# A change to a kernel

A Trainium2 kernel in Tile. Each change is traced through the code before it is run; then its result is given, and at the end why.

## The inputs

From the reference program:

~~~python
D_MODEL = 1024
BATCH = 1
SEQ = 512
DEPTH = 1
ATTN_HEADS = 8
HEAD_DIM = 64
ATTN_WIDTH = ATTN_HEADS * HEAD_DIM
LRU_WIDTH = D_MODEL - ATTN_WIDTH
LRU_BLOCKS = 8
LRU_BLOCK_DIM = LRU_WIDTH // LRU_BLOCKS
MIX_WIDTH = ATTN_WIDTH + LRU_WIDTH
IN_WIDTH = 4 * ATTN_WIDTH + 2 * LRU_WIDTH
MOBA_BLOCK = 256
MOBA_TOPK = 3
QUERY_CHUNK = 8
CONV_WIDTH = 4
LRU_C = 8.0
ROPE_THETA = 10000.0
EPS = 1e-6
kernel_name = "hymba_moba_rglru_block"
_drawn_inputs = setup_inputs
def setup_inputs(seed: int = 0) -> dict:
    key = jax.random.key(seed)
    ks = jax.random.split(key, 20)
    f32 = jnp.float32
    nrm = lambda k, shape, s: jax.random.normal(k, shape, f32) * s
    u = jax.random.uniform(ks[13], (DEPTH, LRU_WIDTH), f32, 0.9, 0.999)
    a0 = u ** (1.0 / LRU_C)
    lru_lambda = jnp.log(a0) - jnp.log1p(-a0)
    return {
        "x": nrm(ks[0], (BATCH, SEQ, D_MODEL), 1.0),
        "c": nrm(ks[1], (BATCH, D_MODEL), 1.0),
        "w_mod": nrm(ks[2], (DEPTH, D_MODEL, 3 * D_MODEL), 0.5 * D_MODEL ** -0.5),
        "b_mod": nrm(ks[3], (DEPTH, 3 * D_MODEL), 0.01),
        "norm_gain": 1.0 + nrm(ks[4], (DEPTH, D_MODEL), 0.02),
        "w_in": nrm(ks[5], (DEPTH, D_MODEL, IN_WIDTH), D_MODEL ** -0.5),
        "conv_w": nrm(ks[6], (DEPTH, CONV_WIDTH, LRU_WIDTH), CONV_WIDTH ** -0.5),
        "conv_b": nrm(ks[7], (DEPTH, LRU_WIDTH), 0.01),
        "w_rgate": nrm(ks[8], (DEPTH, LRU_BLOCKS, LRU_BLOCK_DIM, LRU_BLOCK_DIM), LRU_BLOCK_DIM ** -0.5),
        "b_rgate": nrm(ks[9], (DEPTH, LRU_BLOCKS, LRU_BLOCK_DIM), 0.01),
        "w_igate": nrm(ks[10], (DEPTH, LRU_BLOCKS, LRU_BLOCK_DIM, LRU_BLOCK_DIM), LRU_BLOCK_DIM ** -0.5),
        "b_igate": nrm(ks[11], (DEPTH, LRU_BLOCKS, LRU_BLOCK_DIM), 0.01),
        "lru_lambda": lru_lambda,
        "attn_out_gain": 1.0 + nrm(ks[14], (DEPTH, ATTN_WIDTH), 0.02),
        "lru_out_gain": 1.0 + nrm(ks[15], (DEPTH, LRU_WIDTH), 0.02),
        "w_out": nrm(ks[16], (DEPTH, MIX_WIDTH, D_MODEL), MIX_WIDTH ** -0.5),
        "final_gain": 1.0 + nrm(ks[17], (D_MODEL,), 0.02),
    }
def setup_inputs(seed=0):
    import zlib
    import numpy as np
    out = dict(_drawn_inputs(seed))
    spreads = {}
    factors = {'b_mod': 6.109,
     'norm_gain': 8.0,
     'conv_b': 8.0,
     'w_rgate': 2.699,
     'b_rgate': 64.0,
     'b_igate': 64.0,
     'attn_out_gain': 34.192,
     'lru_out_gain': 32.214,
     'final_gain': 8.583}
    for name, (base, spread) in spreads.items():
        noise = np.random.default_rng([zlib.crc32(name.encode()), seed]).standard_normal(out[name].shape)
        drawn = base * np.exp(spread * noise) if base else spread * noise
        out[name] = __import__('jax').numpy.asarray(drawn.astype(out[name].dtype))
    for name, factor in factors.items():
        out[name] = (out[name] * factor).astype(out[name].dtype)
    return out
~~~

## The kernel

This version passes the check below. Parts that the changes do not touch are left out, as marked.

~~~python
from contextlib import ExitStack
import concourse.bass as bass
import concourse.tile as tile
from concourse import mybir
from concourse._compat import with_exitstack
F32 = mybir.dt.float32
F32R = mybir.dt.float32r
AF = mybir.ActivationFunctionType
OP = mybir.AluOpType
PSUM = bass.MemoryType.PSUM
S = 512
D = 1024
NT = S // 128
ND = D // 128
EPS = 1e-6
BIG = 3.0e38
LRU_C = 8.0
NFIRST = 7
CB0, CB1 = 6.5, 1.5
MOVE = 3.4
V_GAIN, V_SHIFT, V_SCALE, V_GATE = 0, 8, 16, 24
V_CW, V_CB, V_BR, V_BI, V_LAM, V_AG, V_LG = 32, 48, 52, 56, 60, 64, 68
V_C = 72
NV = 80
UNITS = ["a0", "v0", "v1", "v2", "v3", "a1", "k2", "q2", "k3", "q3", "a2", "a3", "x3", "l0", "l1", "l2", "l3"]
SHUF = [(i + 16) % 32 for i in range(32)]
class Buf:
    def __init__(self, pool, shape, dt=F32, name="b", kind=None):
        self.pool, self.shape, self.dt, self.name, self.kind = pool, shape, dt, name, kind
        self.tile, self.writer, self.readers, self.users, self.end = None, None, [], 0, 0.0
    def __getitem__(self, key):
        return self.tile[key]
class Op:
    def __init__(self, eng, cost, fn, r, w, due, table, lat, after, alt):
        self.eng, self.cost, self.fn, self.r, self.w = eng, cost, fn, r, w
        self.due, self.table, self.lat, self.after = due, table, lat, after
        self.ways = {eng: (cost, fn)}
        if alt:
            self.ways[alt[0]] = alt[1:]
        self.deps, self.outs, self.left = [], [], 0
    def ready(self, eng, own):
        return max([self.after] + [d.end + (own if d.eng == eng else d.lat) for d in self.deps])
class Plan:
    WINDOW = {"t2": 9.15, "t4": 14.0, "t8": 20.57, "ps": 5.33}
    LOAD_TABLE = 1.283
    SELF = {"PE": 0.0, "V": 0.11, "A": 0.05, "G": 0.13, "SP": 0.0}
    def __init__(self, slots, limits):
        self.ops, self.slots, self.limits = [], slots, limits
    def op(self, eng, cost, fn, r=(), w=(), due=None, table=None, lat=0.25, after=0.0, alt=None):
        o = Op(eng, cost, fn, list(r), list(w), due, table, lat, after, alt)
        deps = set()
        for b in o.r:
            if b.writer is not None:
                deps.add(b.writer)
        for b in o.w:
            if b.writer is not None:
                deps.add(b.writer)
            deps.update(b.readers)
        for b in o.r:
            b.readers.append(o)
        for b in o.w:
            b.writer, b.readers = o, []
        for b in set(o.r) | set(o.w):
            b.users += 1
        deps.discard(o)
        o.deps = list(deps)
        for d in deps:
            d.outs.append(o)
        o.left = len(deps)
        self.ops.append(o)
        return o
    def emit(self, make):
        for o in reversed(self.ops):
            t = 1e9 if o.due is None else o.due
            for c in o.outs:
                t = min(t, c.due - o.cost - o.lat - (0.6 if c.eng == "PE" and o.eng != "PE" else 0.0))
            o.due = t
        free, table, now = {"SP": 1.65}, "silu", 0.0
        heap = {p: [0.0] * n for p, n in self.slots.items()}
        count = {k: 0 for k in self.limits}
        avail = {}
        for n, o in enumerate(self.ops):
            o.n = n
            if not o.left:
                for e in o.ways:
                    avail.setdefault(e, []).append(o)
        todo = len(self.ops)
        while todo:
            best = None
            for eng, ops in avail.items():
                cands = []
                for o in ops:
                    t = max(free.get(eng, 0.6), o.ready(eng, self.SELF[eng]))
                    new = [b for b in o.w if b.tile is None and b.pool in heap]
                    ok = True
                    need = {}
                    for b in new:
                        h = heap[b.pool]
                        k = need[b.pool] = need.get(b.pool, 0) + 1
                        if len(h) < k or (b.kind and count[b.kind] >= self.limits[b.kind]):
                            ok = False
                            break
                        t = max(t, h[k - 1], o.due - self.WINDOW[b.pool])
                    if ok:
                        cands.append((t, o))
                if not cands:
                    continue
                first = min(t for t, _ in cands)
                t, o = min(((t, o) for t, o in cands if t <= first + 0.12),
                           key=lambda c: (c[1].due + (4.1 if c[1].table and c[1].table != table else 0.0), c[1].n))
                if best is None or t < best[0]:
                    best = (t, o, eng)
            if best is None:
                raise RuntimeError("no instruction can be placed: " + str({
                    e: [(o.due, [b.name for b in o.w]) for o in ops[:4]] for e, ops in avail.items()}))
            t, o, o.eng = best
            o.cost, o.fn = o.ways[o.eng]
            now = max(now, t)
            for b in o.w:
                if b.tile is None:
                    if b.pool in heap:
                        heap[b.pool].sort()
                        heap[b.pool].pop(0)
                        if b.kind:
                            count[b.kind] += 1
                    b.tile = make(b)
            end = t + o.cost
            if o.table and o.table != table:
                end += self.LOAD_TABLE
                table = o.table
            o.fn()
            free[o.eng] = o.end = end
            for e in o.ways:
                avail[e].remove(o)
            for b in set(o.r) | set(o.w):
                b.users -= 1
                b.end = max(b.end, end)
                if not b.users and b.pool in heap:
                    heap[b.pool].append(b.end + (0.2 if b.pool == 'ps' else 0.2))
                    heap[b.pool].sort()
                    if b.kind:
                        count[b.kind] -= 1
            for c in o.outs:
                c.left -= 1
                if not c.left:
                    for e in c.ways:
                        avail.setdefault(e, []).append(c)
            todo -= 1
        return now
@with_exitstack
def tile_hymba_block(ctx: ExitStack, tc: tile.TileContext, x, wss, wgt, win0, wv, winr,
                     wo, wg, vecs, fgain, consts, out):
    nc = tc.nc
    V, A, G, PE, SP = nc.vector, nc.scalar, nc.gpsimd, nc.tensor, nc.sync
    N2, N4, N8 = 41, 21, 3
    pools = {
        "fix": ctx.enter_context(tc.tile_pool(name="fix", bufs=1)),
        "t2": ctx.enter_context(tc.tile_pool(name="t2", bufs=N2)),
        "t4": ctx.enter_context(tc.tile_pool(name="t4", bufs=N4)),
        "t8": ctx.enter_context(tc.tile_pool(name="t8", bufs=N8)),
        "ps": ctx.enter_context(tc.tile_pool(name="ps", bufs=8, space=PSUM)),
        "c": ctx.enter_context(tc.tile_pool(name="c", bufs=40)),
    }
    ctx.enter_context(tc.manual_schedule())
    def make(b):
        if b.pool == "fix":
            return pools["fix"].tile(b.shape, b.dt, name=b.name)
        return pools[b.pool].tile(b.shape, b.dt, name=b.name, tag=b.pool)
    plan = Plan({"t2": N2, "t4": N4, "t8": N8, "ps": 8, "c": 40}, {"side": 6})
    plan.WINDOW = dict(plan.WINDOW, c=1e9)
    op = plan.op
    def t2(name, dt=F32):
        return Buf("t2", [128, 512], dt, name)
    def t4(name, dt=F32, shape=(128, 1024)):
        return Buf("t4", list(shape), dt, name)
    def bank(name, kind=None):
        return Buf("ps", [128, 512], F32, name, kind)
    def col(name):
        return Buf("c", [128, 2], F32, name)
    def fix(name, shape, dt=F32):
        return Buf("fix", list(shape), dt, name)
    def dv(n, ptr=0):
        return 0.075 + n / 960.0 + 0.06 * ptr
    def dv2(n, ptr=0):
        return 0.14 + n / 1920.0 + 0.06 * ptr
    def ac(n, ptr=0, acc=0):
        return 0.09 + n / 1200.0 + 0.1 * ptr + 0.1 * acc
    def acp(n, ptr=0, acc=0):
        return ac(n, ptr, acc) - 0.039
    def copy(n, dst, src, r, w, due=None, psum=False, after=0.0):
        op("A", acp(n) if psum else ac(n), lambda: A.copy(dst(), src()), r, w, due, after=after,
           alt=("V", dv(n) if psum else dv2(n), lambda: V.tensor_copy(dst(), src())))
    def pe(n, passes=1):
        return passes * n / 2250.0
    def load(dst, src, due, view=None, kb=512, after=0.0):
        op("SP", kb / (290.0 if due < -88 else 390.0), lambda: SP.dma_start(dst[:] if view is None else view(dst), src), [], [dst], due, lat=1.1, after=after)
    def mm3(ps, lh, ll, rh, rl, start, stop):
        PE.matmul(ps, lh, rh, start=start, stop=False)
        PE.matmul(ps, lh, rl, start=False, stop=False)
        PE.matmul(ps, ll, rh, start=False, stop=stop)
    def split(src, new, name, n, due=None, scale=None, behind=()):
        hi, lo = new(name + "h", F32R), new(name + "l", F32R)
        if scale is None:
            copy(n, lambda: hi[:], lambda: src[:], [src, *behind], [hi], due)
            op("V", dv(n), lambda: V.tensor_sub(lo[:], src[:], hi[:].bitcast(F32)), [src, hi], [lo], due)
        else:
            op("A", ac(n), lambda: A.activation(hi[:], src[:], AF.Copy, scale=scale), [src], [hi], due)
            op("V", dv(n), lambda: V.scalar_tensor_tensor(lo[:], src[:], scale, hi[:].bitcast(F32),
                                                          op0=OP.mult, op1=OP.subtract), [src, hi], [lo], due)
        return hi, lo
    def like(t):
        return lambda name, dt: t4(name, dt, t.shape)
    def t_first(d):
        return 15.0 + 4.79 * d
    T_REST, STEP = 53.6, 0.94
    def t_step(n):
        return T_REST + STEP * n
    T_OUT = t_step(8 * len(UNITS))
    xt = [t4(f"x{t}") for t in range(NT)]
    vec, ident, cst = fix("vec", [128, NV]), fix("ident", [128, 128]), fix("cst", [128, 1536])
    load(vec, vecs, -100, kb=72)
    load(xt[0], x[0:128, :], -99)
    load(xt[1], x[128:256, :], -97)
    load(ident, consts[:, 1536:1664], -98, kb=64)
    load(xt[2], x[256:384, :], -96)
    load(xt[3], x[384:512, :], -95)
    ws, w0 = {}, {}
    for d in range(ND):
        if d == 0:
            ws[d] = [[t2(f"ws0{j}{n}") for n in range(2)] for j in range(2)]
            for j in (1, 0):
                for n in range(2):
                    load(ws[d][j][n], wss[d][:, j, n * 512:(n + 1) * 512], -93 - j + 0.2 * n, kb=256)
        elif d < 4:
            ws[d] = [t4(f"ws{d}{j}") for j in range(2)]
            for j in (1, 0):
                load(ws[d][j], wss[d][:, j], -90 + 3 * (d - 1) - j)
        else:
            b = Buf("t8", [128, 2, 1024], F32, f"ws{d}")
            load(b, wss[d], t_first(d) - 9, kb=1024)
            ws[d] = [b, b]
        w0[d] = t4(f"w0_{d}", F32, (128, 128 * NFIRST))
        load(w0[d], win0[d], t_first(d) - 8.9 if d >= 4 else -92 + 3 * d, kb=448)
    load(cst, consts[:, 0:1536], t_first(8) - 7, kb=768)
    epsc, ones, junk, ccol = fix("epsc", [128, 1]), fix("ones", [128, 1]), fix("junk", [128, 1]), fix("ccol", [128, ND])
    op("V", 0.1, lambda: V.memset(epsc[:], EPS), [], [epsc], 0)
    op("V", 0.1, lambda: V.memset(ones[:], 1.0), [], [ones], 0)
    op("A", 0.1, lambda: A.activation(ccol[:], vec[:, V_C:V_C + ND], AF.Silu), [vec], [ccol], -5, "silu")
    op("A", 0.1, lambda: A.activation(junk[:], epsc[:], AF.Sqrt), [epsc, ccol], [junk], -4, "sqrt")
    cb = t4("cb")
    for half in range(2):
        ps = bank("cp")
        s = slice(half * 512, (half + 1) * 512)
        def spread(ps=ps, half=half):
            for j in range(4):
                PE.transpose(ps[:, j * 128:(j + 1) * 128], ccol[:, half * 4 + j:half * 4 + j + 1].to_broadcast([128, 128]),
                             ident[:])
        op("PE", 0.85, spread, [ccol, ident], [ps], 2)
        copy(512, lambda s=s: cb[:, s], lambda ps=ps: ps[:], [ps], [cb], CB0 + CB1 * half, True)
    scr = [t4("scr0"), t4("scr1")]
    xps = [bank(f"xp{d}") for d in range(ND - 1)]
    for t in range(NT):
        ss = col("ss")
        if t < 1:
            op("V", dv(1024), lambda t=t, ss=ss: V.scalar_tensor_tensor(
                scr[0][:], xt[t][:], 1.0, xt[t][:], op0=OP.mult, op1=OP.mult, accum_out=ss[:, 0:1]),
               [xt[t]], [scr[0], ss], 4 + t)
        else:
            op("A", ac(1024, 0, 1), lambda t=t, ss=ss: A.activation(
                scr[1][:], xt[t][:], AF.Square, accum_out=ss[:, 0:1]), [xt[t]], [scr[1], ss], 4 + t, after=0.0)
        op("A", 0.2, lambda ss=ss: A.activation(ss[:, 1:2], ss[:, 0:1], AF.Sqrt, bias=epsc[:], scale=1.0 / D),
           [ss, epsc], [ss], 4 + t, "sqrt")
        op("V", 0.1, lambda ss=ss: V.reciprocal(ss[:, 0:1], ss[:, 1:2]), [ss], [ss], 4 + t)
        if t == NT - 1:
            op("A", ac(1024, 1), lambda t=t, ss=ss: A.activation(xt[t][:], xt[t][:], AF.Copy, scale=ss[:, 0:1]),
               [ss, xt[t]], [xt[t]], 4 + t)
        else:
            op("V", dv2(1024, 1), lambda t=t, ss=ss: V.tensor_scalar(xt[t][:], xt[t][:], ss[:, 0:1], None, op0=OP.mult),
               [ss, xt[t]], [xt[t]], 4 + t)
        for d in range(ND - 1):
            op("PE", 0.2, lambda t=t, d=d: PE.transpose(xps[d][:, t * 128:(t + 1) * 128], xt[t][:, d * 128:(d + 1) * 128],
                                                        ident[:]), [xt[t], ident], [xps[d]], 5 + t + 1.0 * d)
    h = [t2(f"h{d}") for d in range(ND)]
    hh = [t2(f"h{d}h", F32R) for d in range(ND)]
    hl = [t2(f"h{d}l", F32R) for d in range(ND)]
    acc = [bank(f"acc{j}") for j in range(NFIRST)]
    op("V", 0.1, lambda: V.tensor_scalar(vec[:, V_SCALE:V_SCALE + ND], vec[:, V_SCALE:V_SCALE + ND], 1.0, None,
                                         op0=OP.add), [vec], [vec], -3)
    gcols = []
    def part(d, j):
        return ws[d][j][:, j] if d >= 4 else ws[d][j][:]
    for d in range(ND):
        sc = col("sc") if d else fix("sc0", [128, 4])
        g = col("g")
        gcols.append(g)
        for j in (1, 0):
            if d == 0:
                for n in range(2):
                    op("V", dv(512), lambda j=j, n=n, sc=sc: V.scalar_tensor_tensor(
                        ws[0][j][n][:], ws[0][j][n][:], 1.0, cb[:, n * 512:(n + 1) * 512], op0=OP.mult, op1=OP.mult,
                        accum_out=sc[:, 2 * n + j:2 * n + j + 1]), [ws[0][j][n], cb], [ws[0][j][n], sc])
                op("V", 0.07, lambda j=j, sc=sc: V.tensor_add(sc[:, j:j + 1], sc[:, j:j + 1], sc[:, 2 + j:3 + j]), [sc], [sc])
                continue
            op("V", dv(1024), lambda d=d, j=j, sc=sc: V.scalar_tensor_tensor(
                part(d, j), part(d, j), 1.0, cb[:], op0=OP.mult, op1=OP.mult, accum_out=sc[:, j:j + 1]),
               [ws[d][j], cb], [ws[d][j], sc], None, after=13.12 if d == 1 else 0.0)
        op("V", 0.2, lambda d=d, sc=sc, g=g: V.tensor_scalar(
            g[:, 1:2], sc[:, 1:2], vec[:, V_SCALE + d:V_SCALE + d + 1], vec[:, V_GAIN + d:V_GAIN + d + 1],
            op0=OP.add, op1=OP.mult), [sc, vec], [g])
        op("V", 0.1, lambda d=d, sc=sc, g=g: V.tensor_add(
            g[:, 0:1], sc[:, 0:1], vec[:, V_SHIFT + d:V_SHIFT + d + 1]), [sc, vec], [g])
    for d in range(ND):
        g = gcols[d]
        src = xps[0] if d == 0 else h[d]
        if 0 < d < ND - 1:
            copy(512, lambda d=d: h[d][:], lambda d=d: xps[d][:], [xps[d]], [h[d]], t_first(0) + 0.4 * d, True,
                 after=t_first(0) - 0.2 if d > 1 else 0.0)
        elif d == ND - 1:
            xp = bank("xp7")
            def tr7(xp=xp):
                for t in range(NT):
                    PE.transpose(xp[:, t * 128:(t + 1) * 128], xt[t][:, D - 128:], ident[:])
            op("PE", 0.5, tr7, xt + [ident], [xp], t_first(3))
            copy(512, lambda: h[ND - 1][:], lambda xp=xp: xp[:], [xp], [h[ND - 1]], psum=True)
        for o in (hh[d], h[d]):
            op("A", ac(512, 2), lambda o=o, src=src, g=g: A.activation(
                o[:], src[:], AF.Identity, bias=g[:, 0:1], scale=g[:, 1:2]), [src, g], [o])
        op("V", dv(512), lambda d=d: V.tensor_sub(hl[d][:], h[d][:], hh[d][:].bitcast(F32)),
           [h[d], hh[d]], [hl[d]])
        wh, wl = split(w0[d], like(w0[d]), f"w0{d}", 128 * NFIRST, behind=[] if d else [g])
        for n, (a, b) in enumerate(((wh, hh[d]), (wl, hh[d]), (wh, hl[d]))):
            for j in range(NFIRST):
                op("PE", pe(512), lambda a=a, b=b, j=j, first=(d == 0 and n == 0), last=(d == ND - 1 and n == 2):
                   PE.matmul(acc[j][:], a[:, j * 128:(j + 1) * 128], b[:], start=first, stop=last),
                   [a, b], [acc[j]], t_first(d) + 0.62 * n + 0.21 * j)
    sp8, spt = fix("sp8", [128, 3, 4]), fix("spt", [128, 4, 4])
    lam = lambda: vec[:, V_LAM:V_LAM + 4]
    e_, s_, p_, q_ = (lambda i=i: spt[:, i] for i in range(4))
    def sp(eng, fn, due=None, table=None):
        op(eng, 0.2 if eng == "G" else 0.1, fn, [vec, spt], [spt], T_REST + 10, table, after=T_REST - 4)
    sp("G", lambda: G.tensor_scalar(p_(), lam(), -1.0, None, op0=OP.mult), t_first(3))
    sp("V", lambda: V.tensor_tensor(q_(), p_(), lam(), op=OP.min), t_first(4))
    sp("A", lambda: A.activation(e_(), q_(), AF.Exp), T_REST + 4, "exp")
    sp("G", lambda: G.tensor_scalar(s_(), e_(), 2.0, None, op0=OP.add))
    sp("V", lambda: V.reciprocal(s_(), s_()))
    sp("G", lambda: G.tensor_tensor(s_(), s_(), e_(), op=OP.mult))
    sp("G", lambda: G.tensor_tensor(q_(), s_(), s_(), op=OP.mult))
    sp("G", lambda: G.tensor_scalar(e_(), q_(), 1.0 / 17, 1.0 / 15, op0=OP.mult, op1=OP.add))
    for n in (13, 11, 9, 7, 5, 3, 1):
        sp("G", lambda: G.tensor_tensor(e_(), e_(), q_(), op=OP.mult))
        sp("G", lambda n=n: G.tensor_scalar(e_(), e_(), 1.0 / n, None, op0=OP.add))
    sp("G", lambda: G.tensor_tensor(e_(), e_(), s_(), op=OP.mult))
    sp("G", lambda: G.tensor_scalar(p_(), p_(), 0.0, None, op0=OP.max))
    sp("G", lambda: G.tensor_scalar(e_(), e_(), 2.0, None, op0=OP.mult))
    sp("G", lambda: G.tensor_tensor(s_(), e_(), p_(), op=OP.add))
    for i, k in enumerate((LRU_C, -LRU_C, -2 * LRU_C)):
        op("G", 0.19, lambda i=i, k=k: G.tensor_scalar(sp8[:, i], s_(), k, None, op0=OP.mult), [spt], [sp8], T_REST + 20)
    QK = {}
    def rope(ps, name, scale, due):
        sh, a = t2("sh"), t2("ra")
        op("V", dv(512), lambda: V.stream_shuffle(sh[:], ps[:], SHUF), [ps], [sh], due)
        op("V", dv(512), lambda: V.tensor_mul(a[:], ps[:], cst[:, 0:512]), [ps, cst], [a], due + 0.1)
        op("V", dv(512), lambda: V.tensor_mul(sh[:], sh[:], cst[:, 512:1024]), [sh, cst], [sh], due + 0.8)
        op("V", dv(512), lambda: V.tensor_add(a[:], a[:], sh[:]), [a, sh], [a])
        hl = parts(a, name, scale)
        QK[name] = stack(hl, name) if name[0] == "q" else (stack(hl, name + "h", 0), stack(hl, name + "l", 1))
    def parts(src, name, scale=None):
        hl = t4(f"{name}hl", F32R, (128, 2, 512))
        sc = 1.0 if scale is None else scale
        op("A", ac(512), lambda: A.activation(hl[:, 0], src[:], AF.Copy, scale=sc), [src], [hl],
           alt=("V", dv2(512, 1), lambda: V.tensor_scalar(hl[:, 0], src[:], sc, None, op0=OP.mult)))
        op("V", dv(512, 1), lambda: V.scalar_tensor_tensor(hl[:, 1], src[:], sc, hl[:, 0].bitcast(F32),
                                                           op0=OP.mult, op1=OP.subtract), [src, hl], [hl])
        return hl
    def stack(hl, name, part=None):
        st = t4(f"{name}s", F32R, (128, 2, 512))
        for s in range(2):
            def move(s=s):
                rows = hl[64 * s:64 * s + 64].bitcast(F32)
                if part is not None:
                    rows = rows[:, part:part + 1].to_broadcast([64, 2, 512])
                SP.dma_start(st[:, s].bitcast(F32), rows)
            op("SP", 0.74, move, [hl], [st], None, lat=MOVE)
        return st
    XC, REC, wgs = {}, {}, {}
    def conv(ps, ch, due, gate_due):
        xl, xc = t2("xl"), t2("xc")
        copy(512, lambda: xl[:], lambda: ps[:], [ps], [xl], due, True)
        w = lambda k: vec[:, V_CW + 4 * ch + k:V_CW + 4 * ch + k + 1]
        op("A", ac(512, 2), lambda: A.activation(xc[:], xl[:], AF.Identity, bias=vec[:, V_CB + ch:V_CB + ch + 1],
                                                 scale=w(3)), [xl, vec], [xc])
        for k in (2, 1, 0):
            s = 3 - k
            op("V", dv(512, 1), lambda k=k, s=s: V.scalar_tensor_tensor(
                xc[:, s:], xl[:, :S - s], w(k), xc[:, s:], op0=OP.mult, op1=OP.add), [xl, xc, vec], [xc])
        hi, lo = split(xc, t2, f"xc{ch}", 512)
        ri = []
        for j, base in ((0, V_BR), (1, V_BI)):
# ... lines 399 to 406 left out
        op("V", dv(512), lambda: V.tensor_mul(i[:], i[:], xc[:]), [i, xc], [i], gate_due + 8)
# ... lines 408 to 414 left out
        op("V", dv(512), lambda: V.scalar_tensor_tensor(th[:], e2[:], 1.0, th[:], op0=OP.add, op1=OP.mult),
           [e2, th], [th], gate_due + 15)
        REC[ch] = (r, i, th)
    def recur(ch, due):
        a, i, th = REC[ch]
        op("A", ac(512), lambda: A.activation(th[:], th[:], AF.Sqrt), [th], [th], due, "sqrt")
        op("V", dv(512), lambda: V.tensor_mul(i[:], i[:], th[:]), [i, th], [i], due + 3)
        op("V", dv(1024), lambda: V.tensor_tensor_scan(th[:], a[:], i[:], 0.0, op0=OP.mult, op1=OP.add),
           [a, i, th], [th], due + 4)
        REC[ch] = th
    gcol, grow = fix("gcol", [128, 8]), fix("grow", [128, 1024])
    def gate_col(j, due):
        w = t4("wgt")
        load(w, wgt[j], due - 6)
        op("V", dv(1024), lambda: V.scalar_tensor_tensor(w[:], w[:], 1.0, cb[:], op0=OP.mult, op1=OP.mult,
                                                         accum_out=gcol[:, j:j + 1]), [w, cb], [w, gcol], due)
        op("V", 0.1, lambda: V.tensor_add(gcol[:, j:j + 1], gcol[:, j:j + 1], vec[:, V_GATE + j:V_GATE + j + 1]),
           [gcol, vec], [gcol], due)
    def gate_row(half, due):
        ps = bank("gr", "side")
        def tr():
            for j in range(4):
                PE.transpose(ps[:, j * 128:(j + 1) * 128],
                             gcol[:, half * 4 + j:half * 4 + j + 1].to_broadcast([128, 128]), ident[:])
        op("PE", 0.5, tr, [gcol, ident], [ps], due)
        copy(512, lambda: grow[:, half * 512:(half + 1) * 512], lambda: ps[:], [ps], [grow], None, True)
    PT, Y, sqsum = {}, {}, {}
    ATT, SZ = {}, {}
# ... lines 443 to 447 left out
        ps = [bank("sc", "side") for _ in range(2)]
        def scores():
            for s in range(2):
                for part in range(2):
                    PE.matmul(ps[s][:, :n], q[:, s, m], ks[part][:, s, :n], start=part == 0, stop=part == 1)
# ... lines 453 to 456 left out
            op("V", dv(n) + 0.085, lambda s=s, z=z: V.tensor_tensor_reduce(
                out=z[:, :n], in0=ps[s][:, :n], in1=cst[:, 1536 - n:1536], op0=OP.add, op1=OP.min, scale=1.0, scalar=BIG,
                accum_out=mn[s][:, 0:1]), [ps[s], cst], [z, mn[s]])
# ... lines 460 to 467 left out
            op("V", dv2(n, 1), lambda s=s, z=z: V.tensor_scalar(z[:, :n], z[:, :n], rs[:, s:s + 1], None, op0=OP.mult),
               [z, rs], [z], alt=("A", ac(n, 1), lambda s=s, z=z: A.activation(
                   z[:, :n], z[:, :n], AF.Copy, scale=rs[:, s:s + 1])))
# ... lines 471 to 474 left out
            def av():
                for k in range(4):
                    for s in range(2):
                        PE.matmul(ps2[64 * s:64 * s + 64, k * 128:], vt[k][:, (2 * p + s) * 64:(2 * p + s + 1) * 64],
                                  pts[s][:, k, k * 128:], start=(k == 0), stop=(k == 3))
            op("PE", 2.2, av, pts + vt, [ps2], due + 7.62)
            ATT[p] = ps2
    def transposed(z, pt, i, n, m, due):
        tp = bank("tp", "side")
        def tr():
            for k in range(i + 1):
                PE.transpose(tp[:, k * 128:(k + 1) * 128], z[:, k * 128:(k + 1) * 128], ident[:])
        op("PE", 0.111 * (i + 1), tr, [z, ident], [tp], due + 5.71)
        copy(n, lambda: pt[:, 0:i + 1, m], lambda: tp[:, :n].rearrange("p (k q) -> p k q", q=128), [tp], [pt], None, True)
    def branch_out(br, p, src, sz, due):
        sq, y = t2("sq"), t2("y")
        op("A", ac(512), lambda: A.activation(sq[:], src[:], AF.Square), [src], [sq], due,
           alt=("V", dv(512), lambda: V.tensor_mul(sq[:], src[:], src[:])) if br == "l" else None)
# ... lines 493 to 496 left out
            op("V", dv(512), lambda: V.tensor_add(acc_[:], acc_[:], sq[:]), [acc_, sq], [acc_], due + 6)
        base = (V_AG if br == "a" else V_LG) + p
        op("V", dv(512, 1), lambda: V.scalar_tensor_tensor(
            y[:], src[:], vec[:, base:base + 1], sz[:], op0=OP.mult, op1=OP.mult), [src, vec, sz], [y], due)
        Y[br, p] = split(y, t2, f"y{br}{p}", 512, due + 0.57)
    def silu(ps, due):
        z = t2("sz")
        op("A", acp(512), lambda: A.activation(z[:], ps[:], AF.Silu), [ps], [z], due, "silu")
        return z
# ... lines 506 to 510 left out
        t0 = t_step(8 * u)
        ps = bank("pj")
# ... lines 513 to 553 left out
    done = 0
    def attend_until(t):
        nonlocal done
        while done < 16 and t_att[done] < t and f"q{att[done][0]}" in QK:
            attend(*att[done], t_att[done])
            p = att[done][0]
            if p in ATT and p in SZ and ("a", p) not in Y:
                branch_out("a", p, ATT[p], SZ[p], t_att[done] + 11)
            done += 1
    for u, name in enumerate(UNITS):
        kind, idx = name[0], int(name[1])
        t1 = t_step(8 * (u + 1))
        ps = unit(u)
# ... lines 567 to 582 left out
    load(fg, bass.AP(tensor=fgain.tensor, offset=fgain.offset, ap=[[0, 128], [1, D]]), T_OUT)
# ... lines 584 to 587 left out
    def branch_rms(br, due):
        ps, r = bank("ss"), fix(f"rb{br}", [128, 4])
        def dots():
            for t in range(NT):
                PE.matmul(ps[:, t:t + 1], sqsum[br][:, t * 128:(t + 1) * 128], ones[:], start=True, stop=True)
        op("PE", 0.9, dots, [sqsum[br], ones], [ps], due)
        op("A", 0.2, lambda: A.activation(r[:], ps[:, 0:4], AF.Sqrt, bias=epsc[:], scale=1.0 / 512), [ps, epsc], [r],
           None, "sqrt")
        op("V", 0.1, lambda: V.reciprocal(r[:], r[:]), [r], [r])
        rb[br] = r
# ... lines 598 to 600 left out
    for g in range(4):
        br, half = "al"[g // 2], g % 2
        s = slice(half * 512, (half + 1) * 512)
        t0 = T_OUT + g * 10.4
# ... lines 605 to 610 left out
            op("V", dv(1024), lambda w=w, s=s: V.tensor_mul(
                w[:], w[:], grow[:, None, s].to_broadcast([128, 2, 512])), [w, grow], [w], t0 - 7 + 2 * j)
            wos.append(split(w, like(w), f"wo{g}{j}", 1024, t0 - 5 + 2 * j))
        for t in range(NT):
            m = slice(t * 128, (t + 1) * 128)
            cuts = (0, 256, 512) if g == 3 and t == NT - 1 else (0, 512)
            for n, (lo, up) in enumerate(zip(cuts, cuts[1:])):
# ... lines 618 to 627 left out
                op("V", dv(w, 1), lambda t=t, ps=ps, c0=c0, c1=c1, br=br: V.scalar_tensor_tensor(
                    res[t][:, c0:c1], ps[:, :c1 - c0], rb[br][:, t:t + 1], res[t][:, c0:c1], op0=OP.mult, op1=OP.add),
                   [ps, rb[br], res[t]] + ([ssq[t - 1]] if n else []), [res[t]], t1)
# ... lines 631 to 634 left out
                    op("V", dv(w, 1), lambda t=t, c0=c0, c1=c1, o=o, q=q: V.scalar_tensor_tensor(
                        o[:, :c1 - c0], res[t][:, c0:c1], 1.0, res[t][:, c0:c1], op0=OP.mult, op1=OP.mult,
                        accum_out=ssq[t][:, q:q + 1]), [res[t]], [ssq[t], o], t1 + 0.2)
# ... lines 638 to 641 left out
                    op("V", 0.1, lambda t=t: V.tensor_scalar(
                        ssq[t][:, 0:1], ssq[t][:, 0:1], 1.0 / D, EPS, op0=OP.mult, op1=OP.add), [ssq[t]], [ssq[t]], t1 + 4)
                    op("V", dv(512), lambda t=t: V.tensor_mul(outa[t][:], res[t][:, 0:512], fg[:, 0:512]),
                       [res[t], fg], [outa[t]], t1 + 5)
                elif c1 < D:
                    op("V", 0.1, lambda t=t, q=q: V.scalar_tensor_tensor(
                        ssq[t][:, 0:1], ssq[t][:, q:q + 1], 1.0 / D, ssq[t][:, 0:1], op0=OP.mult, op1=OP.add),
                       [ssq[t]], [ssq[t]], t1 + 0.6)
                else:
# ... lines 651 to 656 left out
                    for e in range(0, 512, step):
# ... lines 658 to 661 left out
                        op("V", dv(step, 1), lambda t=t, sa=sa, sb=sb: V.scalar_tensor_tensor(
                            outb[t][:, sa], res[t][:, sb], ssq[t][:, 3:4], fg[:, sb], op0=OP.mult, op1=OP.mult),
                           [res[t], ssq[t], fg], [outb[t]], t1 + 1.5)
                        if t == NT - 1 and e:
                            op("A", 0.1, lambda t=t, sa=sa: A.dma_start(out[t * 128:(t + 1) * 128, sa], outa[t][:, sa]),
                               [outa[t]], [], t1 + 2)
                        else:
                            op("SP", step / 700, lambda t=t, sa=sa: SP.dma_start(
                                out[t * 128:(t + 1) * 128, sa], outa[t][:, sa]), [outa[t]], [], t1 + 2)
                        op("SP", step / 700, lambda t=t, sa=sa, sb=sb: SP.dma_start(
                            out[t * 128:(t + 1) * 128, sb], outb[t][:, sa]), [outb[t]], [], t1 + 2)
    plan.emit(make)
def _columns():
    half = [list(range(0, 16)) + list(range(32, 48)), list(range(16, 32)) + list(range(48, 64))]
    head = half[0] + half[1]
    qk = lambda base, p: [base + (2 * p + s) * 64 + j for s in range(2) for j in head]
    blk = lambda base, j: list(range(base + j * 128, base + (j + 1) * 128))
    q = [qk(0, p) for p in range(4)]
    k = [qk(512, p) for p in range(4)]
    za = [blk(1536, j) for j in range(4)]
    xl = [blk(2048, j) for j in range(4)]
    zl = [blk(2560, j) for j in range(4)]
    first = q[0] + k[0] + q[1] + k[1] + xl[0] + xl[1] + xl[2]
    by = dict(k2=k[2], q2=q[2], k3=k[3], q3=q[3], x3=xl[3], **{f"a{j}": za[j] for j in range(4)},
              **{f"l{j}": zl[j] for j in range(4)})
    rest = [by[n] for n in UNITS if n[0] != "v"]
    return head, first, rest
def kernel(**inputs):
    import numpy as np
    import concourse.bacc as _bacc
    from concourse.bass_utils import run_bass_kernel_spmd as _run
    c_ = np.ascontiguousarray
    f = np.float32
    w = {n: np.asarray(a) for n, a in inputs.items()}
    head, first, rest = _columns()
    w_mod = w["w_mod"][0].T.reshape(3, 8, 128, 1024)
    wss = c_(np.stack([w_mod[0], w_mod[1]], axis=2))
    w_in = w["w_in"][0]
    wv = c_(w_in[:, 1024:1536].reshape(4, 2, 128, 512).transpose(0, 2, 1, 3))
    winr = np.stack([w_in[:, cols].reshape(8, 128, 128).transpose(1, 0, 2) for cols in rest])
    wg = np.zeros((128, 8, 128), f)
    for ch in range(4):
        for j, name in enumerate(("w_rgate", "w_igate")):
            for s in range(2):
                b = slice(64 * s, 64 * s + 64)
                wg[b, 2 * ch + j, b] = w[name][0, 2 * ch + s]
    rows = [w["norm_gain"].reshape(8, 128), w["b_mod"].reshape(24, 128),
            w["conv_w"][0].reshape(4, 4, 128).transpose(1, 0, 2).reshape(16, 128),
            w["conv_b"].reshape(4, 128), w["b_rgate"].reshape(4, 128), w["b_igate"].reshape(4, 128),
            w["lru_lambda"].reshape(4, 128), w["attn_out_gain"].reshape(4, 128),
            w["lru_out_gain"].reshape(4, 128), w["c"].reshape(8, 128)]
    vecs = c_(np.concatenate(rows).T)
    pos = np.arange(S, dtype=np.float64)
    inv = 10000.0 ** (-np.arange(0, 64, 2) / 64)
    ang = pos[None, :] * inv[:, None]
    ch = np.array(head * 2)
    sign = np.where(ch < 32, f(-1), f(1))[:, None]
    tab = np.zeros((128, 1664), f)
    tab[:, 0:512] = np.cos(ang)[ch % 32]
    tab[:, 512:1024] = np.sin(ang)[ch % 32] * sign
    tri = np.arange(128)
    tab[:, 1408:1536] = np.where(tri[None, :] > tri[:, None], f(BIG), f(0))
    tab[:, 1536:1664] = np.eye(128, dtype=f)
    arrays = dict(
        x=c_(w["x"][0]), wss=wss, wgt=c_(w_mod[2]),
        win0=c_(w_in[:, first].reshape(8, 128, 128 * NFIRST)), wv=wv, winr=c_(winr),
        wo=c_(w["w_out"][0].reshape(2, 2, 2, 128, 2, 512).transpose(0, 4, 1, 3, 2, 5).reshape(8, 128, 2, 512)), wg=wg, vecs=vecs,
        fgain=c_(w["final_gain"].reshape(1, 1024)), consts=tab)
    nc = _bacc.Bacc("TRN2", target_bir_lowering=False, num_devices=1)
    ins, args = {}, []
    for n, a in arrays.items():
        ins[f"in_{n}_dram"] = a
        args.append(nc.dram_tensor(f"in_{n}_dram", a.shape, mybir.dt.from_np(a.dtype), kind="ExternalInput").ap())
    args.append(nc.dram_tensor("out_0_dram", (S, D), F32, kind="ExternalOutput").ap())
    with tile.TileContext(nc) as tc:
        tile_hymba_block(tc, *args)
    r = _run(nc, [ins], core_ids=[0])
    return r.results[0]["out_0_dram"].reshape(1, S, D)
~~~

## The check

Each version is built for the chip and then run in the instruction-level simulator with its race detector on. The run must end, and the outputs must be finite and agree with the reference within bounds. A version can fail by a data race, a semaphore race, a deadlock, NaN or inf, wrong values, a read of memory that it has not written, or a refusal by the build. The simulator fills memory that was never written with NaN and refuses most reads of bytes that still belong to an earlier tile. Tile gives a tile its slot at its first write; tiles of one tag take their slots in the order in which the code first writes them, while other ready work may be reordered; a deadlock over slots is found when the kernel is built.

## Change 1, to the kernel above

~~~diff
--- before.py
+++ after.py
@@ -5,6 +5,7 @@
 from concourse._compat import with_exitstack
 F32 = mybir.dt.float32
 F32R = mybir.dt.float32r
+BF16 = mybir.dt.bfloat16
 AF = mybir.ActivationFunctionType
 OP = mybir.AluOpType
 PSUM = bass.MemoryType.PSUM
@@ -16,7 +17,7 @@
 BIG = 3.0e38
 LRU_C = 8.0
 NFIRST = 7
-CB0, CB1 = 6.5, 1.5
+NWARM = 34
 MOVE = 3.4
 V_GAIN, V_SHIFT, V_SCALE, V_GATE = 0, 8, 16, 24
 V_CW, V_CB, V_BR, V_BI, V_LAM, V_AG, V_LG = 32, 48, 52, 56, 60, 64, 68
@@ -75,7 +76,7 @@
             for c in o.outs:
                 t = min(t, c.due - o.cost - o.lat - (0.6 if c.eng == "PE" and o.eng != "PE" else 0.0))
             o.due = t
-        free, table, now = {"SP": 1.65}, "silu", 0.0
+        free, table, now = {"SP": 1.15}, None, 0.0
         heap = {p: [0.0] * n for p, n in self.slots.items()}
         count = {k: 0 for k in self.limits}
         avail = {}
@@ -117,7 +118,7 @@
             o.cost, o.fn = o.ways[o.eng]
             now = max(now, t)
             for b in o.w:
-                if b.tile is None:
+                if b.tile is None and b.pool != "view":
                     if b.pool in heap:
                         heap[b.pool].sort()
                         heap[b.pool].pop(0)
@@ -192,8 +193,8 @@
            alt=("V", dv(n) if psum else dv2(n), lambda: V.tensor_copy(dst(), src())))
     def pe(n, passes=1):
         return passes * n / 2250.0
-    def load(dst, src, due, view=None, kb=512, after=0.0):
-        op("SP", kb / (290.0 if due < -88 else 390.0), lambda: SP.dma_start(dst[:] if view is None else view(dst), src), [], [dst], due, lat=1.1, after=after)
+    def load(dst, src, due, kb=512, queue=SP):
+        op("SP", kb / 390.0, lambda: queue.dma_start(dst[:], src), [], [dst], due, lat=1.1)
     def mm3(ps, lh, ll, rh, rl, start, stop):
         PE.matmul(ps, lh, rh, start=start, stop=False)
         PE.matmul(ps, lh, rl, start=False, stop=False)
@@ -211,41 +212,45 @@
     def like(t):
         return lambda name, dt: t4(name, dt, t.shape)
     def t_first(d):
-        return 15.0 + 4.79 * d
-    T_REST, STEP = 53.6, 0.94
+        return T_FIRST + 4.79 * d
+    T_FIRST, T_REST, STEP = 11.6, 50.0, 0.94
     def t_step(n):
         return T_REST + STEP * n
     T_OUT = t_step(8 * len(UNITS))
     xt = [t4(f"x{t}") for t in range(NT)]
     vec, ident, cst = fix("vec", [128, NV]), fix("ident", [128, 128]), fix("cst", [128, 1536])
-    load(vec, vecs, -100, kb=72)
+    load(vec, vecs, -100, kb=40)
     load(xt[0], x[0:128, :], -99)
-    load(xt[1], x[128:256, :], -97)
-    load(ident, consts[:, 1536:1664], -98, kb=64)
-    load(xt[2], x[256:384, :], -96)
-    load(xt[3], x[384:512, :], -95)
+    load(xt[1], x[128:256, :], -98, queue=A)
     ws, w0 = {}, {}
     for d in range(ND):
-        if d == 0:
-            ws[d] = [[t2(f"ws0{j}{n}") for n in range(2)] for j in range(2)]
-            for j in (1, 0):
-                for n in range(2):
-                    load(ws[d][j][n], wss[d][:, j, n * 512:(n + 1) * 512], -93 - j + 0.2 * n, kb=256)
-        elif d < 4:
+        w0[d] = t4(f"w0_{d}", F32, (128, 128 * NFIRST))
+        if d < 4:
             ws[d] = [t4(f"ws{d}{j}") for j in range(2)]
             for j in (1, 0):
-                load(ws[d][j], wss[d][:, j], -90 + 3 * (d - 1) - j)
+                load(ws[d][j], wss[d][:, j], -90 + 3 * (d - 1) - j if d else -97 + (1 - j))
         else:
             b = Buf("t8", [128, 2, 1024], F32, f"ws{d}")
             load(b, wss[d], t_first(d) - 9, kb=1024)
             ws[d] = [b, b]
-        w0[d] = t4(f"w0_{d}", F32, (128, 128 * NFIRST))
-        load(w0[d], win0[d], t_first(d) - 8.9 if d >= 4 else -92 + 3 * d, kb=448)
+        load(w0[d], win0[d], t_first(d) - 8.9 if d >= 4 else -92 + 3 * d if d else -95, kb=448)
+        if d == 0:
+            for t in (2, 3):
+                load(xt[t], x[t * 128:(t + 1) * 128, :], -96 + t)
     load(cst, consts[:, 0:1536], t_first(8) - 7, kb=768)
+    op("G", 0.3, lambda: G.memset(ident[:], 1.0), [], [ident], -10)
+    op("G", 0.6, lambda: G.affine_select(out=ident[:], in_=ident[:], compare_op=OP.is_equal, fill=0.0, base=0,
+                                         pattern=[[-1, 128]], channel_multiplier=1), [ident], [ident], -10)
+    warm, spare = t2("warm", BF16), bank("spare")
+    op("V", 0.3, lambda: V.memset(warm[:], 1.0), [], [warm], -10)
+    for n in range(NWARM):
+        op("PE", 0.32 if n < 11 else 0.235, lambda: PE.matmul(spare[:], warm[:, 0:128], warm[:], start=True, stop=True),
+           [warm], [spare], 8.0 + 0.05 * n)
     epsc, ones, junk, ccol = fix("epsc", [128, 1]), fix("ones", [128, 1]), fix("junk", [128, 1]), fix("ccol", [128, ND])
-    op("V", 0.1, lambda: V.memset(epsc[:], EPS), [], [epsc], 0)
+    op("V", 0.1, lambda: V.memset(epsc[:], EPS), [], [epsc], -20)
     op("V", 0.1, lambda: V.memset(ones[:], 1.0), [], [ones], 0)
-    op("A", 0.1, lambda: A.activation(ccol[:], vec[:, V_C:V_C + ND], AF.Silu), [vec], [ccol], -5, "silu")
+    op("A", 0.1, lambda: A.activation(junk[:], epsc[:], AF.Silu), [epsc], [junk], -6, "silu")
+    op("A", 0.1, lambda: A.activation(ccol[:], vec[:, V_C:V_C + ND], AF.Silu), [vec, junk], [ccol], -5, "silu")
     op("A", 0.1, lambda: A.activation(junk[:], epsc[:], AF.Sqrt), [epsc, ccol], [junk], -4, "sqrt")
     cb = t4("cb")
     for half in range(2):
@@ -255,84 +260,80 @@
             for j in range(4):
                 PE.transpose(ps[:, j * 128:(j + 1) * 128], ccol[:, half * 4 + j:half * 4 + j + 1].to_broadcast([128, 128]),
                              ident[:])
-        op("PE", 0.85, spread, [ccol, ident], [ps], 2)
-        copy(512, lambda s=s: cb[:, s], lambda ps=ps: ps[:], [ps], [cb], CB0 + CB1 * half, True)
+        op("PE", 0.6, spread, [ccol, ident], [ps], 2)
+        copy(512, lambda s=s: cb[:, s], lambda ps=ps: ps[:], [ps], [cb], 4.5 + 0.5 * half, True)
+    xs = [Buf("t2", [128, 128], F32, f"xs{t}") for t in range(NT)]
+    xdue = (5.5, 6.5, 11.0, 12.5)
     scr = [t4("scr0"), t4("scr1")]
-    xps = [bank(f"xp{d}") for d in range(ND - 1)]
     for t in range(NT):
-        ss = col("ss")
-        if t < 1:
-            op("V", dv(1024), lambda t=t, ss=ss: V.scalar_tensor_tensor(
-                scr[0][:], xt[t][:], 1.0, xt[t][:], op0=OP.mult, op1=OP.mult, accum_out=ss[:, 0:1]),
-               [xt[t]], [scr[0], ss], 4 + t)
-        else:
-            op("A", ac(1024, 0, 1), lambda t=t, ss=ss: A.activation(
-                scr[1][:], xt[t][:], AF.Square, accum_out=ss[:, 0:1]), [xt[t]], [scr[1], ss], 4 + t, after=0.0)
+        ss, due = col("ss"), xdue[t]
+        op("A", ac(1024, 0, 1), lambda t=t, ss=ss: A.activation(
+            scr[t % 2][:], xt[t][:], AF.Square, accum_out=ss[:, 0:1]), [xt[t]], [scr[t % 2], ss], due,
+           alt=("V", dv(1024), lambda t=t, ss=ss: V.scalar_tensor_tensor(
+               scr[t % 2][:], xt[t][:], 1.0, xt[t][:], op0=OP.mult, op1=OP.mult, accum_out=ss[:, 0:1])) if t else None)
         op("A", 0.2, lambda ss=ss: A.activation(ss[:, 1:2], ss[:, 0:1], AF.Sqrt, bias=epsc[:], scale=1.0 / D),
-           [ss, epsc], [ss], 4 + t, "sqrt")
-        op("V", 0.1, lambda ss=ss: V.reciprocal(ss[:, 0:1], ss[:, 1:2]), [ss], [ss], 4 + t)
-        if t == NT - 1:
-            op("A", ac(1024, 1), lambda t=t, ss=ss: A.activation(xt[t][:], xt[t][:], AF.Copy, scale=ss[:, 0:1]),
-               [ss, xt[t]], [xt[t]], 4 + t)
-        else:
-            op("V", dv2(1024, 1), lambda t=t, ss=ss: V.tensor_scalar(xt[t][:], xt[t][:], ss[:, 0:1], None, op0=OP.mult),
-               [ss, xt[t]], [xt[t]], 4 + t)
-        for d in range(ND - 1):
-            op("PE", 0.2, lambda t=t, d=d: PE.transpose(xps[d][:, t * 128:(t + 1) * 128], xt[t][:, d * 128:(d + 1) * 128],
-                                                        ident[:]), [xt[t], ident], [xps[d]], 5 + t + 1.0 * d)
+           [ss, epsc], [ss], due + 0.2, "sqrt")
+        op("V", 0.1, lambda ss=ss: V.reciprocal(ss[:, 0:1], ss[:, 1:2]), [ss], [ss], due + 0.3)
+        for dst, cut, late in ((xs[t], slice(0, 128), 0.4), (xt[t], slice(128, D), 2.5)):
+            o = (lambda d_, c_: d_[:] if d_ in xs else d_[:, c_])
+            n = cut.stop - cut.start
+            op("A", ac(n, 1), lambda t=t, ss=ss, dst=dst, cut=cut, o=o: A.activation(
+                o(dst, cut), xt[t][:, cut], AF.Copy, scale=ss[:, 0:1]), [ss, xt[t]], [dst], due + late,
+               alt=("V", dv2(n, 1), lambda t=t, ss=ss, dst=dst, cut=cut, o=o: V.tensor_scalar(
+                   o(dst, cut), xt[t][:, cut], ss[:, 0:1], None, op0=OP.mult)))
     h = [t2(f"h{d}") for d in range(ND)]
     hh = [t2(f"h{d}h", F32R) for d in range(ND)]
     hl = [t2(f"h{d}l", F32R) for d in range(ND)]
     acc = [bank(f"acc{j}") for j in range(NFIRST)]
     op("V", 0.1, lambda: V.tensor_scalar(vec[:, V_SCALE:V_SCALE + ND], vec[:, V_SCALE:V_SCALE + ND], 1.0, None,
                                          op0=OP.add), [vec], [vec], -3)
-    gcols = []
     def part(d, j):
         return ws[d][j][:, j] if d >= 4 else ws[d][j][:]
-    for d in range(ND):
-        sc = col("sc") if d else fix("sc0", [128, 4])
-        g = col("g")
-        gcols.append(g)
+    def gain(d):
+        sc, g = col("sc"), col("g")
         for j in (1, 0):
-            if d == 0:
-                for n in range(2):
-                    op("V", dv(512), lambda j=j, n=n, sc=sc: V.scalar_tensor_tensor(
-                        ws[0][j][n][:], ws[0][j][n][:], 1.0, cb[:, n * 512:(n + 1) * 512], op0=OP.mult, op1=OP.mult,
-                        accum_out=sc[:, 2 * n + j:2 * n + j + 1]), [ws[0][j][n], cb], [ws[0][j][n], sc])
-                op("V", 0.07, lambda j=j, sc=sc: V.tensor_add(sc[:, j:j + 1], sc[:, j:j + 1], sc[:, 2 + j:3 + j]), [sc], [sc])
-                continue
-            op("V", dv(1024), lambda d=d, j=j, sc=sc: V.scalar_tensor_tensor(
+            op("V", dv(1024), lambda: V.scalar_tensor_tensor(
                 part(d, j), part(d, j), 1.0, cb[:], op0=OP.mult, op1=OP.mult, accum_out=sc[:, j:j + 1]),
-               [ws[d][j], cb], [ws[d][j], sc], None, after=13.12 if d == 1 else 0.0)
-        op("V", 0.2, lambda d=d, sc=sc, g=g: V.tensor_scalar(
+               [ws[d][j], cb], [ws[d][j], sc])
+        op("V", 0.2, lambda: V.tensor_scalar(
             g[:, 1:2], sc[:, 1:2], vec[:, V_SCALE + d:V_SCALE + d + 1], vec[:, V_GAIN + d:V_GAIN + d + 1],
             op0=OP.add, op1=OP.mult), [sc, vec], [g])
-        op("V", 0.1, lambda d=d, sc=sc, g=g: V.tensor_add(
-            g[:, 0:1], sc[:, 0:1], vec[:, V_SHIFT + d:V_SHIFT + d + 1]), [sc, vec], [g])
-    for d in range(ND):
-        g = gcols[d]
-        src = xps[0] if d == 0 else h[d]
-        if 0 < d < ND - 1:
-            copy(512, lambda d=d: h[d][:], lambda d=d: xps[d][:], [xps[d]], [h[d]], t_first(0) + 0.4 * d, True,
-                 after=t_first(0) - 0.2 if d > 1 else 0.0)
-        elif d == ND - 1:
-            xp = bank("xp7")
-            def tr7(xp=xp):
-                for t in range(NT):
-                    PE.transpose(xp[:, t * 128:(t + 1) * 128], xt[t][:, D - 128:], ident[:])
-            op("PE", 0.5, tr7, xt + [ident], [xp], t_first(3))
-            copy(512, lambda: h[ND - 1][:], lambda xp=xp: xp[:], [xp], [h[ND - 1]], psum=True)
+        op("V", 0.1, lambda: V.tensor_add(g[:, 0:1], sc[:, 0:1], vec[:, V_SHIFT + d:V_SHIFT + d + 1]), [sc, vec], [g])
+        return g
+    def rows_turned(d, t0, t1):
+        xp = bank(f"xp{d}")
+        def turn():
+            for t in range(t0, t1):
+                PE.transpose(xp[:, t * 128:(t + 1) * 128], xs[t][:] if d == 0 else xt[t][:, d * 128:(d + 1) * 128], ident[:])
+        op("PE", 0.11 * (t1 - t0), turn, (xs if d == 0 else xt)[t0:t1] + [ident], [xp], t_first(d) - 1.3 + (0 if t1 == NT else -2))
+        return xp
+    def modulated(d, xp, g, c, done):
+        n = c.stop - c.start
         for o in (hh[d], h[d]):
-            op("A", ac(512, 2), lambda o=o, src=src, g=g: A.activation(
-                o[:], src[:], AF.Identity, bias=g[:, 0:1], scale=g[:, 1:2]), [src, g], [o])
-        op("V", dv(512), lambda d=d: V.tensor_sub(hl[d][:], h[d][:], hh[d][:].bitcast(F32)),
-           [h[d], hh[d]], [hl[d]])
-        wh, wl = split(w0[d], like(w0[d]), f"w0{d}", 128 * NFIRST, behind=[] if d else [g])
-        for n, (a, b) in enumerate(((wh, hh[d]), (wl, hh[d]), (wh, hl[d]))):
+            op("A", acp(n, 2), lambda o=o: A.activation(
+                o[:, c], xp[:, c], AF.Identity, bias=g[:, 0:1], scale=g[:, 1:2]), [xp, g], [o] + ([done[0]] if o is hh[d] else []))
+        op("V", dv(n), lambda: V.tensor_sub(hl[d][:, c], h[d][:, c], hh[d][:, c].bitcast(F32)),
+           [h[d], done[0]], [hl[d], done[1]])
+    def accumulate(d, w, hp, c, due):
+        n = (c.stop - c.start) / 512
+        for i, (a, b, k) in enumerate(((0, 0, hh), (1, 0, hh), (0, 1, hl))):
             for j in range(NFIRST):
-                op("PE", pe(512), lambda a=a, b=b, j=j, first=(d == 0 and n == 0), last=(d == ND - 1 and n == 2):
-                   PE.matmul(acc[j][:], a[:, j * 128:(j + 1) * 128], b[:], start=first, stop=last),
-                   [a, b], [acc[j]], t_first(d) + 0.62 * n + 0.21 * j)
+                op("PE", pe(512 * n), lambda a=a, k=k, j=j, first=(d == 0 and i == 0), last=(d == ND - 1 and i == 2):
+                   PE.matmul(acc[j][:, c], w[a][:, j * 128:(j + 1) * 128], k[d][:, c], start=first, stop=last),
+                   [w[a], hp[b]], [acc[j]], due + (0.62 * i + 0.21 * j) * n)
+    g = gain(0)
+    w = split(w0[0], like(w0[0]), "w00", 128 * NFIRST)
+    for half in range(2):
+        c = slice(256 * half, 256 * half + 256)
+        xp = rows_turned(0, 2 * half, 2 * half + 2)
+        done = [Buf("view", None), Buf("view", None)]
+        modulated(0, xp, g, c, done)
+        accumulate(0, w, done, c, t_first(0) - 1.4 + 3.8 * half)
+    for d in range(1, ND):
+        g, xp = gain(d), rows_turned(d, 0, NT)
+        modulated(d, xp, g, slice(0, 512), (hh[d], hl[d]))
+        w = split(w0[d], like(w0[d]), f"w0{d}", 128 * NFIRST)
+        accumulate(d, w, (hh[d], hl[d]), slice(0, 512), t_first(d))
     sp8, spt = fix("sp8", [128, 3, 4]), fix("spt", [128, 4, 4])
     lam = lambda: vec[:, V_LAM:V_LAM + 4]
     e_, s_, p_, q_ = (lambda i=i: spt[:, i] for i in range(4))
@@ -716,12 +717,11 @@
     ang = pos[None, :] * inv[:, None]
     ch = np.array(head * 2)
     sign = np.where(ch < 32, f(-1), f(1))[:, None]
-    tab = np.zeros((128, 1664), f)
+    tab = np.zeros((128, 1536), f)
     tab[:, 0:512] = np.cos(ang)[ch % 32]
     tab[:, 512:1024] = np.sin(ang)[ch % 32] * sign
     tri = np.arange(128)
     tab[:, 1408:1536] = np.where(tri[None, :] > tri[:, None], f(BIG), f(0))
-    tab[:, 1536:1664] = np.eye(128, dtype=f)
     arrays = dict(
         x=c_(w["x"][0]), wss=wss, wgt=c_(w_mod[2]),
         win0=c_(w_in[:, first].reshape(8, 128, 128 * NFIRST)), wv=wv, winr=c_(winr),
~~~

### Trace

1. The diff, hunk by hunk.
- Adds `BF16` and `NWARM`, removes `CB0, CB1`.
- `emit`: SP starts at 1.15, the starting table is `None`, and a Buf of pool "view" gets no tile.
- `load` loses `view` and `after` and gains `queue`.
- `T_FIRST`, `T_REST` and `STEP` are restated. The `ident` load goes, `xt[1]` moves to the A queue, and `ws[0]` becomes two t4 tiles.
- `ident` is built on GpSimd. 34 warm matmuls run from t2 tile `warm` into PSUM tile `spare`.
- `junk` gets a Silu before `ccol`.
- x: new t2 tiles `xs` (128 wide), and `xt[t]` is scaled only in columns 128 to 1023. The seven `xps` banks go.
- `gain(d)`, `rows_turned`, `modulated` and `accumulate` replace the d loops. d = 0 runs in two halves of 256 columns.
- `tab` shrinks to 1536 columns.

2. Emission and "view". `done = [Buf("view", None), Buf("view", None)]` has no tile. Is it ever indexed? `modulated` puts `done[0]` and `done[1]` only in the read and write lists, and the lambdas index `hh[d]`, `h[d]` and `hl[d]`. `emit`, the heap accesses ask `b.pool in heap`, and "view" is not a key. The marker orders the first half's subtract and matmuls behind its activation. Nothing closes badly here.

3. `ident`. Who writes it now? `G.memset(ident[:], 1.0)`, then `affine_select` with value p - i, `is_equal`, fill 0.0: ones stay where p equals i. Both touch SBUF, so the GpSimd ban on PSUM is not met. Each `PE.transpose` lists `ident` as read, so the plan places it after the select. `load(cst, consts[:, 0:1536], ...)` matches the 1536 columns of `tab`.

4. Warm matmuls. `warm` is written whole by `V.memset` before the first; the output is [128, 512] fp32, one bank of 2048 bytes, and each matmul carries `start=True, stop=True`. Nothing reads `spare`. Early banks are `spare`, two `cp`, `xp0` and then seven `acc`. `spare` and `cp` finish without `acc`, and an `xp` bank is freed by the activations, which do not need `acc` either. The printed lines show no circular wait.

5. x. `xs[t]` takes `xt[t][:, 0:128]` times the reciprocal; the second op scales `xt[t][:, 128:D]` in place. `rows_turned` uses `xs[t][:]` at d = 0 and `xt[t][:, d * 128:(d + 1) * 128]` for d = 1 to 7, columns 128 to 1023. Every column read is scaled once. The lambdas bind `dst`, `cut` and `o` as defaults, and `d_ in xs` compares Buf objects by identity. Closed.

6. `gain(d)`. The old line was `lambda d=d, j=j, sc=sc: V.scalar_tensor_tensor(`; the new one is `lambda: V.scalar_tensor_tensor(part(d, j), part(d, j), 1.0, cb[:], ..., accum_out=sc[:, j:j + 1])`. When is `j` read? `plan.op` only stores the function; `o.fn()` runs in `emit`, long after `gain` returned. `j` is a local of `gain`, and `for j in (1, 0)` leaves it at 0. `d` and `sc` are fixed per call, so only `j` is late.
- Trip d = 0: the op recorded for j = 1 runs as `part(0, 0)` with `accum_out=sc[:, 0:1]`. The op recorded for j = 0 runs the same instruction, on data already multiplied by `cb` once.
- Trip d = 4: `ws[4][0][:, 0]` twice, `sc[:, 0:1]` twice. Trip d = 7 is the same.
So `sc[:, 1:2]` has no writer in any trip.

7. Could the first lambda meet an absent tile and stop the build? It needs `ws[0][0].tile`. Load dues are -97 for `ws[0][1]` and -96 for `ws[0][0]`, adjacent on SP. The op recorded for j = 1 waits for the first load's end plus 1.1 and also for `cb`, while the second load starts at the first one's end. Dues for d = 1 are -91 and -90, adjacent too, and from d = 4 both entries are one Buf. As far as the printed costs show, the tile exists, so no Python error precedes the run.

8. Who reads `sc[:, 1:2]`? `V.tensor_scalar(g[:, 1:2], sc[:, 1:2], vec[...], vec[...], op0=OP.add, op1=OP.mult)`. `sc` is `col("sc")`, a tile of pool "c" with 40 slots. The printed users so far are four `ss`, eight `sc` and eight `g`, 20 in all, so these slots are fresh and nothing earlier filled them. The simulator has NaN there. NaN plus a number, times a number, is NaN, so `g[:, 1:2]` is NaN on all 128 partitions.

9. Following it on: `A.activation(o[:, c], xp[:, c], AF.Identity, bias=g[:, 0:1], scale=g[:, 1:2])` computes scale times input plus bias, so `hh[0]` and `h[0]` are NaN. `accumulate` feeds that into all seven `acc` banks. No order of the queues gives column 1 a writer.

10. `accumulate` at d = 0. Half 0 writes `acc[j][:, 0:256]`: `first` is true at i = 0, then i = 1 and i = 2 add. Half 1 then issues `start=True` into `acc[j][:, 256:512]` of the same bank. The Trainium skill (PSUM) says such a matmul clears the written-bits of the whole 2 KiB bank on the quadrants it writes, not only of its own columns. The plan chains writes of `acc[j]`, so half 0 is complete before. At d = 1, `start=False` over 0:512 finds the bits of columns 0 to 255 clear and overwrites them; d = 0's sum for the first 256 rows of the sequence is lost. This is a second fault, which the NaN hides.

11. Remaining places. `hh[0]` and `hl[0]` are read through `done`, so the plan counts fewer users of them. The t2 tiles named in the changed part are 24 of `h`, `hh`, `hl`, four `xs` and `warm`, 29 of 41, so an early count does not fill the pool. `xt[1]` on the A queue: the Trainium skill (DMA) states that issuing engines give no completion order; readers list `xt[1]` and Tile makes the semaphores. The bodies of `unit`, `conv` and `attend` are partly left out, and any use of `load`'s dropped arguments there is unseen.

12. Weighing. The unwritten `sc[:, 1:2]` is certain on every schedule and is met at the first `gain`, before any `acc` matmul; the cleared written-bits come later. Since never-written memory is NaN rather than refused, the expected appearance is a NaN in `g[:, 1:2]` that spreads to the output. Its root is a read of unwritten bytes, so G is the near alternative. The forecast is failure by NaN.

Verdict before the run: it produces NaN or inf (chance of passing: 3 in 100).

### Result

The version read memory that it had not written, or went out of bounds.

~~~text
RuntimeError: Attempt to read data for sbuf tensor sc_157 (id: 26) accessed memory that's uninitialized
~~~

## Trying a fix

Steps 6 to 8 found this. `sc_157` is one `sc` of `gain`, 157 and 26 only identify it, and the uninitialized bytes are `sc[:, 1:2]`. The lambda must bind `j`. Step 10's second `start=True` needs a cure in the same patch.

~~~diff
--- before.py
+++ after.py
@@ -293,5 +293,5 @@
         sc, g = col("sc"), col("g")
         for j in (1, 0):
-            op("V", dv(1024), lambda: V.scalar_tensor_tensor(
+            op("V", dv(1024), lambda j=j: V.scalar_tensor_tensor(
                 part(d, j), part(d, j), 1.0, cb[:], op0=OP.mult, op1=OP.mult, accum_out=sc[:, j:j + 1]),
                [ws[d][j], cb], [ws[d][j], sc])
@@ -319,5 +319,5 @@
         for i, (a, b, k) in enumerate(((0, 0, hh), (1, 0, hh), (0, 1, hl))):
             for j in range(NFIRST):
-                op("PE", pe(512 * n), lambda a=a, k=k, j=j, first=(d == 0 and i == 0), last=(d == ND - 1 and i == 2):
+                op("PE", pe(512 * n), lambda a=a, k=k, j=j, first=(d == 0 and i == 0 and c.start == 0), last=(d == ND - 1 and i == 2):
                    PE.matmul(acc[j][:, c], w[a][:, j * 128:(j + 1) * 128], k[d][:, c], start=first, stop=last),
                    [w[a], hp[b]], [acc[j]], due + (0.62 * i + 0.21 * j) * n)
~~~

Each recorded op now writes its own column of `sc`, so both are filled before `g`. Half 0 alone clears the bits of each `acc` bank; half 1 finds columns 256 to 511 clear, overwrites them, and d = 1 adds everywhere. No tile, cost or due changes, so the emission order stays. The remaining risk is early release of `hh[0]` and `hl[0]` in the plan's count, or a fault in lines left out. Chance of passing: 84 in 100.

The patched version passed the check.

The message is gone and the outputs agree with the reference; the patched version was not run on a chip. The patch cures both faults by the code, adds no order and gives up nothing of the change: both halves of 256 columns stay. The two hunks were run together, so the run does not show what the `c.start == 0` hunk does alone. The lower count of users of `hh[0]` and `hl[0]` stays and did no harm in this run.

## Why change 1 failed

The rule comes from Python and the code: a lambda reads an enclosing local when it is called, and `emit` calls `o.fn()` after `gain` has returned. The kernel before the change wrote `lambda d=d, j=j, sc=sc`, which bound the index when the op was recorded. The read that was refused is likely the `V.tensor_scalar(g[:, 1:2], sc[:, 1:2], ...)`, the only printed read of column 1.

A chip would be harmed (not run): the code leaves the scale to old bytes and the shift to a wrong sum.

The second rule is the written-bits rule of step 10: a matmul with `start=True` clears the bits of the whole bank on the quadrants it writes, so none may come there while an earlier sum still has matmuls to be added. Before the change each `acc` bank had one `start=True` matmul, over all 512 columns.

The trace in hindsight. The forecast of failure and its root in steps 6 and 8 were right; the kind was wrong. Step 6 decided it by taking `j` as 0 when `o.fn()` runs.

False, step 12: "never-written memory is NaN rather than refused"; the run shows the read refused as uninitialized. The NaN that step 8 puts into `g[:, 1:2]` and step 9's spread of it were therefore never reached, and what kept step 10's fault from showing was the refusal, not "the NaN".

The count of 20 pool "c" tiles (4 + 8 + 8) and of 29 t2 tiles (24 + 4 + 1) recount. The result settles step 7: the build got past the late `part` lookup.

Step 10's second fault was never run alone: the failing version stopped before its effect could show, and the patched version has `c.start == 0` in `first`. Step 11 left `unit`, `conv` and `attend` open; the pass of the patched version shows no fault there.

To carry over. When a lambda is recorded in a loop and runs later, as after a loop body is moved into a helper, check that every name the loop reassigns is bound when the lambda is recorded, and that each column that is read of an accumulator tile keeps a writer. When an accumulation is cut into column halves of one PSUM bank and the sums of both are open at once, check that only the first matmul there has `start=True`; a half whose last matmul is done keeps its data when the bits are cleared.
